# Order of the ScalarE work inside the projection loop: block evacuation, q/k deviations and GLA gate pre-activations

A Trainium2 kernel in raw Bass, reviewed for correctness before it was run.

## The reference

~~~python
import jax
import jax.numpy as jnp
from jax import lax
import numpy as np
D_MODEL = 1024
BATCH = 1
SEQ = 128
DEPTH = 2
DEC_BATCH = 1
DEC_SEQ = 512
PAST_LEN = 128
GRID_W = 64
EPS = 1e-6
ADA_CHUNKS = 6
GLA_W = D_MODEL // 4
GLA_DK = 64
GLA_DV = 64
GLA_HEADS = GLA_W // GLA_DV
GLA_RANK = 16
GLA_NORMALIZER = 16.0
GLA_CHUNK = 64
CONV_W = D_MODEL // 4
CONV_GROUPS = 4
CONV_K = 31
HEAD_DIM = 64
ATT_W = D_MODEL // 2
ATT_HEADS = ATT_W // HEAD_DIM
ATT_KV_HEADS = 2
ATT_GROUP = ATT_HEADS // ATT_KV_HEADS
Q_BLOCK = 128
ROPE_THETA = 10000.0
MIX_W = GLA_W + CONV_W + ATT_W
IN_SIZES = (GLA_HEADS * GLA_DK, GLA_HEADS * GLA_DK, GLA_W, GLA_W, GLA_RANK, GLA_RANK,
            CONV_W, CONV_W, ATT_W, ATT_KV_HEADS * HEAD_DIM, ATT_KV_HEADS * HEAD_DIM)
IN_COLS = sum(IN_SIZES)
PEER_HEADS = 8
PEER_NKEYS = 128
PEER_EXPERTS = PEER_NKEYS * PEER_NKEYS
PEER_DKEY = 128
PEER_TOPK = 16
TOKEN_BLOCK = 128
kernel_name = 'hymba_gla_conformer_gqa_peer_diffusion_step'
def rms_norm(x, g):
    xf = x.astype(jnp.float32)
    y = xf * lax.rsqrt(jnp.mean(xf * xf, axis=-1, keepdims=True) + EPS)
    return (y * g.astype(jnp.float32)).astype(x.dtype)
def group_layer_norm(u, g, b):
    bsz, t, ch = u.shape
    uf = u.astype(jnp.float32).reshape(bsz, t, CONV_GROUPS, ch // CONV_GROUPS)
    d = uf - jnp.mean(uf, axis=-1, keepdims=True)
    y = (d * lax.rsqrt(jnp.mean(d * d, axis=-1, keepdims=True) + EPS)).reshape(bsz, t, ch)
    return (y * g.astype(jnp.float32) + b.astype(jnp.float32)).astype(u.dtype)
def rope_axis(x, pos):
    m = x.shape[-1] // 2
    freqs = ROPE_THETA ** (-jnp.arange(m, dtype=jnp.float32) / m)
    ang = pos.astype(jnp.float32)[:, None] * freqs[None, :]
    cos = jnp.cos(ang)[None, :, None, :]
    sin = jnp.sin(ang)[None, :, None, :]
    xf = x.astype(jnp.float32)
    x1, x2 = xf[..., :m], xf[..., m:]
    return jnp.concatenate([x1 * cos - x2 * sin, x1 * sin + x2 * cos], axis=-1).astype(x.dtype)
def rope_2d(x):
    t = x.shape[1]
    rows = t // GRID_W
    pos = jnp.arange(rows * GRID_W)
    half = x.shape[-1] // 2
    return jnp.concatenate([rope_axis(x[..., :half], pos // GRID_W),
                            rope_axis(x[..., half:], pos % GRID_W)], axis=-1)
def attend(q, k, v):
    bsz, t = q.shape[:2]
    nb = t // Q_BLOCK
    qb = q.reshape(bsz, nb, Q_BLOCK, ATT_KV_HEADS, ATT_GROUP, HEAD_DIM).transpose(1, 0, 2, 3, 4, 5)
    def block(qi):
        s = jnp.einsum('bqkgd,bskd->bkgqs', qi, k).astype(jnp.float32)
        p = jax.nn.softmax(s, axis=-1).astype(v.dtype)
        return jnp.einsum('bkgqs,bskd->bqkgd', p, v)
    o = lax.map(block, qb)
    return o.transpose(1, 0, 2, 3, 4, 5).reshape(bsz, t, ATT_W)
def gla_chunk_scan(q, k, v, log_a, s0):
    bsz, t, nh, _ = q.shape
    n = t // GLA_CHUNK
    def chunks(z):
        return z.astype(jnp.float32).reshape(bsz, n, GLA_CHUNK, nh, z.shape[-1]).transpose(1, 0, 3, 2, 4)
    qc, kc, vc = chunks(q), chunks(k), chunks(v)
    bc = jnp.cumsum(chunks(log_a), axis=-2)
    lower = jnp.tril(jnp.ones((GLA_CHUNK, GLA_CHUNK), dtype=bool))
    def step(state, inp):
        qi, ki, vi, bi = inp
        q_dec = qi * jnp.exp(bi)
        k_dec = ki * jnp.exp(-bi)
        a = jnp.where(lower, jnp.einsum('bhid,bhjd->bhij', q_dec, k_dec), 0.0)
        o = jnp.einsum('bhij,bhje->bhie', a, vi) + jnp.einsum('bhid,bhde->bhie', q_dec, state)
        b_last = bi[:, :, -1, :]
        state = state * jnp.exp(b_last)[..., None] + jnp.einsum(
            'bhjd,bhje->bhde', ki * jnp.exp(b_last[:, :, None, :] - bi), vi)
        return state, o
    state, o = lax.scan(step, s0.astype(jnp.float32), (qc, kc, vc, bc))
    o = o.transpose(1, 0, 3, 2, 4).reshape(bsz, t, nh, v.shape[-1])
    return o.astype(q.dtype), state
def dwconv(u, w, b):
    ch = u.shape[-1]
    y = lax.conv_general_dilated(u, w[:, None, :].astype(u.dtype), (1,), [(CONV_K // 2, CONV_K // 2)],
                                 dimension_numbers=('NWC', 'WIO', 'NWC'), feature_group_count=ch)
    return y + b
def peer(h, wq, sub_keys, peer_u, peer_v):
    bsz, t, d = h.shape
    flat = h.reshape(-1, TOKEN_BLOCK, d)
    def block(xb):
        n = xb.shape[0]
        qry = (xb @ wq).reshape(n, PEER_HEADS, 2, PEER_DKEY // 2)
        s1 = jnp.einsum('nhd,hkd->nhk', qry[:, :, 0], sub_keys[:, 0]).astype(jnp.float32)
        s2 = jnp.einsum('nhd,hkd->nhk', qry[:, :, 1], sub_keys[:, 1]).astype(jnp.float32)
        v1, i1 = lax.top_k(s1, PEER_TOPK)
        v2, i2 = lax.top_k(s2, PEER_TOPK)
        cand = (v1[..., :, None] + v2[..., None, :]).reshape(n, PEER_HEADS, PEER_TOPK * PEER_TOPK)
        cidx = (i1[..., :, None] * PEER_NKEYS + i2[..., None, :]).reshape(n, PEER_HEADS, PEER_TOPK * PEER_TOPK)
        sc, pos = lax.top_k(cand, PEER_TOPK)
        idx = jnp.take_along_axis(cidx, pos, axis=-1)
        g = jax.nn.softmax(sc, axis=-1)
        act = jax.nn.gelu(jnp.einsum('nd,nhkd->nhk', xb, peer_u[idx]).astype(jnp.float32), approximate=False)
        w = (g * act).astype(xb.dtype)
        return jnp.einsum('nhk,nhkd->nd', w, peer_v[idx])
    return lax.map(block, flat).reshape(bsz, t, d)
def trunk_layer(x, cvec, p, l, ctx):
    bsz, t, _ = x.shape
    m = jax.nn.silu(cvec) @ p['ada_w'][l] + p['ada_b'][l]
    m = m.reshape(m.shape[:-1] + (1, ADA_CHUNKS, D_MODEL))
    shift1, scale1, gate1, shift2, scale2, gate2 = [m[..., i, :] for i in range(ADA_CHUNKS)]
    h = rms_norm(x, p['norm1_g'][l]) * (1 + scale1) + shift1
    proj = h @ p['w_in'][l]
    gq, gk, gv, gg, gaf, gab, cval, cgate, aq, ak, av = jnp.split(
        proj, np.cumsum(IN_SIZES)[:-1].tolist(), axis=-1)
    def heads(z, dh):
        return z.reshape(bsz, t, -1, dh)
    la_f = jax.nn.log_sigmoid((gaf @ p['gla_a_w_f'][l] + p['gla_a_b_f'][l]).astype(jnp.float32)) / GLA_NORMALIZER
    la_b = jax.nn.log_sigmoid((gab @ p['gla_a_w_b'][l] + p['gla_a_b_b'][l]).astype(jnp.float32)) / GLA_NORMALIZER
    qg = heads(gq, GLA_DK) * (GLA_DK ** -0.5)
    kg = heads(gk, GLA_DK)
    vg = heads(gv, GLA_DV)
    if ctx is None:
        s0_f = jnp.zeros((bsz, GLA_HEADS, GLA_DK, GLA_DV), jnp.float32)
        s0_b = s0_f
    else:
        s0_f, s0_b = ctx[2], ctx[3]
    o_f, s_f = gla_chunk_scan(qg, kg, vg, heads(la_f, GLA_DK), s0_f)
    o_b, s_b = gla_chunk_scan(jnp.flip(qg, 1), jnp.flip(kg, 1), jnp.flip(vg, 1),
                              jnp.flip(heads(la_b, GLA_DK), 1), s0_b)
    o_gla = rms_norm(o_f + jnp.flip(o_b, 1), p['gla_norm_g'][l]) * jax.nn.silu(heads(gg, GLA_DV))
    o_gla = o_gla.reshape(bsz, t, GLA_W)
    u = cval * jax.nn.sigmoid(cgate)
    u = dwconv(u, p['conv_w'][l], p['conv_b'][l])
    u = jax.nn.silu(group_layer_norm(u, p['conv_norm_g'][l], p['conv_norm_b'][l]))
    qa = rms_norm(heads(aq, HEAD_DIM), p['q_norm_g'][l])
    ka = rms_norm(heads(ak, HEAD_DIM), p['k_norm_g'][l])
    va = heads(av, HEAD_DIM)
    if ctx is None:
        keys, vals = ka, va
    else:
        qa = rope_2d(qa)
        keys = jnp.concatenate([ctx[0], rope_2d(ka)], axis=1)
        vals = jnp.concatenate([ctx[1], va], axis=1)
    qa = (qa * (HEAD_DIM ** -0.5)).reshape(bsz, t, ATT_KV_HEADS, ATT_GROUP, HEAD_DIM)
    o_att = attend(qa, keys, vals)
    mix = jnp.concatenate([o_gla, u, o_att], axis=-1) @ p['w_out'][l]
    x = x + gate1 * mix
    h2 = rms_norm(x, p['norm2_g'][l]) * (1 + scale2) + shift2
    x = x + gate2 * peer(h2, p['peer_wq'][l], p['peer_keys'][l], p['peer_u'][l], p['peer_v'][l])
    return x, ka, va, s_f.astype(x.dtype), s_b.astype(x.dtype)
def setup_inputs(seed: int = 0) -> dict:
    key = jax.random.key(seed)
    ks = jax.random.split(key, 32)
    def nrm(k, shape, s):
        return jax.random.normal(k, shape, jnp.float32) * s
    def gain(k, shape):
        return 1.0 + 0.02 * jax.random.normal(k, shape, jnp.float32)
    return {
        'x_prompt': nrm(ks[0], (BATCH, SEQ, D_MODEL), 1.0),
        'x_sample': nrm(ks[1], (DEC_BATCH, DEC_SEQ, D_MODEL), 1.0),
        'c': nrm(ks[2], (DEC_BATCH, D_MODEL), 1.0),
        'cache_k': nrm(ks[3], (DEC_BATCH, DEPTH, PAST_LEN, ATT_KV_HEADS, HEAD_DIM), 1.0),
        'cache_v': nrm(ks[4], (DEC_BATCH, DEPTH, PAST_LEN, ATT_KV_HEADS, HEAD_DIM), 1.0),
        'state_gla': nrm(ks[5], (DEC_BATCH, DEPTH, 2, GLA_HEADS, GLA_DK, GLA_DV), 1.0),
        'c_ctx': nrm(ks[6], (D_MODEL,), 1.0),
        'ada_w': nrm(ks[7], (DEPTH, D_MODEL, ADA_CHUNKS * D_MODEL), 0.5 * D_MODEL ** -0.5),
        'ada_b': nrm(ks[8], (DEPTH, ADA_CHUNKS * D_MODEL), 0.02),
        'norm1_g': gain(ks[9], (DEPTH, D_MODEL)),
        'norm2_g': gain(ks[10], (DEPTH, D_MODEL)),
        'w_in': nrm(ks[11], (DEPTH, D_MODEL, IN_COLS), D_MODEL ** -0.5),
        'gla_a_w_f': nrm(ks[12], (DEPTH, GLA_RANK, GLA_HEADS * GLA_DK), GLA_RANK ** -0.5),
        'gla_a_b_f': nrm(ks[13], (DEPTH, GLA_HEADS * GLA_DK), 0.02),
        'gla_a_w_b': nrm(ks[14], (DEPTH, GLA_RANK, GLA_HEADS * GLA_DK), GLA_RANK ** -0.5),
        'gla_a_b_b': nrm(ks[15], (DEPTH, GLA_HEADS * GLA_DK), 0.02),
        'gla_norm_g': gain(ks[16], (DEPTH, GLA_HEADS, GLA_DV)),
        'conv_w': nrm(ks[17], (DEPTH, CONV_K, CONV_W), CONV_K ** -0.5),
        'conv_b': nrm(ks[18], (DEPTH, CONV_W), 0.02),
        'conv_norm_g': gain(ks[19], (DEPTH, CONV_W)),
        'conv_norm_b': nrm(ks[20], (DEPTH, CONV_W), 0.02),
        'q_norm_g': gain(ks[21], (DEPTH, HEAD_DIM)),
        'k_norm_g': gain(ks[22], (DEPTH, HEAD_DIM)),
        'w_out': nrm(ks[23], (DEPTH, MIX_W, D_MODEL), MIX_W ** -0.5),
        'peer_wq': nrm(ks[24], (DEPTH, D_MODEL, PEER_HEADS * PEER_DKEY), D_MODEL ** -0.5),
        'peer_keys': nrm(ks[25], (DEPTH, PEER_HEADS, 2, PEER_NKEYS, PEER_DKEY // 2), (PEER_DKEY // 2) ** -0.5),
        'peer_u': nrm(ks[26], (DEPTH, PEER_EXPERTS, D_MODEL), D_MODEL ** -0.5),
        'peer_v': nrm(ks[27], (DEPTH, PEER_EXPERTS, D_MODEL), 0.5),
    }
def reference(x_prompt, x_sample, c, cache_k, cache_v, state_gla, c_ctx, ada_w, ada_b, norm1_g, norm2_g,
              w_in, gla_a_w_f, gla_a_b_f, gla_a_w_b, gla_a_b_b, gla_norm_g, conv_w, conv_b,
              conv_norm_g, conv_norm_b, q_norm_g, k_norm_g, w_out, peer_wq, peer_keys, peer_u, peer_v):
    p = {'ada_w': ada_w, 'ada_b': ada_b, 'norm1_g': norm1_g, 'norm2_g': norm2_g, 'w_in': w_in,
         'gla_a_w_f': gla_a_w_f, 'gla_a_b_f': gla_a_b_f, 'gla_a_w_b': gla_a_w_b, 'gla_a_b_b': gla_a_b_b,
         'gla_norm_g': gla_norm_g, 'conv_w': conv_w, 'conv_b': conv_b, 'conv_norm_g': conv_norm_g,
         'conv_norm_b': conv_norm_b, 'q_norm_g': q_norm_g, 'k_norm_g': k_norm_g, 'w_out': w_out,
         'peer_wq': peer_wq, 'peer_keys': peer_keys, 'peer_u': peer_u, 'peer_v': peer_v}
    x = x_prompt
    ks_, vs_, sts_ = [], [], []
    for l in range(DEPTH):
        x, k_l, v_l, sf_l, sb_l = trunk_layer(x, c_ctx, p, l, None)
        ks_.append(k_l)
        vs_.append(v_l)
        sts_.append(jnp.stack([sf_l, sb_l], axis=1))
    y_prompt = x
    new_cache_k = jnp.stack(ks_, axis=1)
    new_cache_v = jnp.stack(vs_, axis=1)
    new_state_gla = jnp.stack(sts_, axis=1)
    x = x_sample
    for l in range(DEPTH):
        ctx = (cache_k[:, l], cache_v[:, l], state_gla[:, l, 0], state_gla[:, l, 1])
        x, _, _, _, _ = trunk_layer(x, c, p, l, ctx)
    y_sample = x
    return (y_prompt, y_sample, new_cache_k, new_cache_v, new_state_gla)
_drawn_inputs = setup_inputs
def setup_inputs(seed=0):
    import zlib
    import numpy as np
    out = dict(_drawn_inputs(seed))
    spreads = {}
    factors = {'cache_k': 4.191,
     'cache_v': 3.635,
     'state_gla': 7.217,
     'norm2_g': 3.152,
     'gla_a_b_f': 8.0,
     'gla_a_b_b': 7.613,
     'gla_norm_g': 7.266,
     'conv_b': 5.72,
     'conv_norm_g': 7.351,
     'conv_norm_b': 7.608,
     'q_norm_g': 8.0,
     'k_norm_g': 3.31}
    for name, (base, spread) in spreads.items():
        noise = np.random.default_rng([zlib.crc32(name.encode()), seed]).standard_normal(out[name].shape)
        drawn = base * np.exp(spread * noise) if base else spread * noise
        out[name] = jnp.asarray(drawn.astype(out[name].dtype))
    for name, factor in factors.items():
        out[name] = (out[name] * factor).astype(out[name].dtype)
    return out
~~~

## The kernel before

This version passed the check below.

Parts that the change does not touch are left out, as marked.

~~~python
import numpy as np
import concourse.bass as bass
from concourse import mybir
from contextlib import ExitStack
F32 = mybir.dt.float32
U32 = mybir.dt.uint32
BF16 = mybir.dt.bfloat16
ALU = mybir.AluOpType
ACT = mybir.ActivationFunctionType
AX = mybir.AxisListType
P = 128
D = 1024
KT = D // P
DEPTH = 2
N_SAMPLE, N_PROMPT = 512, 128
NTOK = N_SAMPLE + N_PROMPT
NT = NTOK // P
NT_S = N_SAMPLE // P
CHUNK = 64
NCH = NTOK // CHUNK
TAPS = 31
PAD = TAPS // 2
EPS = 1e-6
NCOLS = 2336
GQ0, GK0, GV0, GG0, GA0, CV0, CG0, AQ0, AK0, AV0 = 0, 256, 512, 768, 1024, 1056, 1312, 1568, 2080, 2208
HEADS, TOPK, NKEYS = 8, 16, 128
EXPERTS = NKEYS * NKEYS
WRING = 3
RING = 8
DIAGS = 4
LIVE = 4
T = 40
C_ID, C_MEAN, C_ROT, C_DUP, C_MASK, C_COS, C_SIN, C_SCAN, C_IOTA, C_ONE, C_EYE2 = (
    0, 128, 256, 384, 640, 896, 1408, 1920, 2560, 2576, 2578)
C_END = 2642
HALF = P // 2
R_CB, R_CNG, R_CNB, R_GLG, R_ABF, R_ABB, R_QG, R_KG, R_END = 62, 64, 66, 68, 70, 72, 74, 75, 76
def group_of(t):
    return 0 if t < NT_S else 1
def build(nc, x_prompt, x_sample, c, cache_k, cache_v, state_gla, c_ctx, ada_w, ada_b, norm1_g, norm2_g,
          w_in, gla_a_w_f, gla_a_b_f, gla_a_w_b, gla_a_b_b, gla_norm_g, conv_w, conv_b,
# ... lines 42 to 44 left out
    with ctx:
        def sb(name, shape, dt=F32):
            return ctx.enter_context(nc.sbuf_tensor(name, shape, dt))
        def sem(name):
            return ctx.enter_context(nc.semaphore(name))
        CST = sb("constants", [P, C_END])
        X = sb("residual", [P, NT, D])
# ... lines 52 to 93 left out
        A = sb("arena", [P, 37680])
# ... lines 95 to 104 left out
        HT = at3(6144, KT, NTOK)
# ... lines 106 to 108 left out
        SQ = at(19456, NTOK)
        SD = at(20096, NTOK)
        RT = at(20736, N_SAMPLE)
        CK = at(21248, P)
        KC = at(21376, P)
        CV = at3(21504, 2, NTOK)
        CG = at3(22784, 2, NTOK)
        AQ = at3(24064, 4, NTOK)
        AK = at(26624, NTOK)
        GA = A[0:32, 27264:27904]
        GK = at3(27904, 2, NTOK)
        GQ = at3(29184, 2, NTOK)
        GG = at3(30464, 2, NTOK)
        UPW = N_SAMPLE + N_PROMPT + 4 * PAD
        UP = at3(31744, 2, UPW)
        VT = at3(33144, NT, 384)
        vec_rows = A[0:R_END, 24064:24192]
        CX = at3(11264, 2, NTOK)
        CVAL = at(12544, P)
        KOUT = at(12672, P)
        MIX = at3(6144, KT, NTOK)
        KTD = at3(16512, 2, 768)
        PR = at3(18432, 2, NTOK)
        PRT = at3(19712, 2, NTOK)
        OTOK = at(20992, 512)
        LZ = at3(21504, 4, NTOK)
        ST = [A[:, i:i + 1408].rearrange("p (s e) -> p s e", s=11) for i in (16384, 17792, 19200, 27904)]
        LA = at3(0, 4, NTOK)
        KK = LZ
        QD = at3(12800, 4, NTOK)
        KD = [at(i, NTOK) for i in (26624, 27264, 31744, 32384)]
        KKT = A[:, 35064:37624].rearrange("p (i t f) -> p i t f", i=4, t=NT)
        ATM = A[:, 25472:26496].rearrange("p (r h d i) -> p r h d i", r=2, h=2, d=2)
        OG = at3(21504, 2, NTOK)
        OSQ = at3(22784, 2, NTOK)
        OSD = at3(24064, 2, NTOK)
        CSQ = at3(2560, 2, NTOK)
        WOUT = [at3(0, 4, D), at3(12288, 4, D)]
        TMP = at(34168, D)
        gain2 = at(35192, D)
        xsq = at(11264, D)
        UR = at3(0, RING, D)
        VR = at3(8192, RING, D)
        WQ = at3(16384, KT, D)
        H2 = at3(26624, 2, D)
        H2T = at3(28672, KT, P)
        KRAW = at3(32000, HEADS, P)
        QT = at(29824, P)
        SCC = at3(29952, 2, NKEYS)
        SC2 = at3(30208, 2, NKEYS)
        CAND = at(30464, 256)
        CAND2 = at(30720, 256)
        OH = at(30976, 512)
        DG = at3(31488, DIAGS, HALF)
        KEYS = at3(24576, HEADS, 256)
        PS = ctx.enter_context(nc.psum_tensor("ps", [P, 8, 512], F32))
        PSF = PS[:, :, :].rearrange("p b n -> p (b n)")
# ... lines 166 to 169 left out
        S = {n: sem(n) for n in (
            "const_in", "cond_in", "x_in", "adab_in", "gain1_in", "gain2_in", "gate_in", "mod2_in", "vec_in",
            "wv_in", "ck_in", "misc_in", "st_in", "keys_in", "wq_in",
            "cond_zero", "cond_ready", "m_ps", "m_row_done", "mod_out", "mc_ps", "mc_done", "mc_ready",
            "ss_done", "ms_done", "sd_done", "h_ready", "ht_ps", "ht_act", "ht_dve", "vec_ps", "vec_ready", "proj_ps",
            "proj_ev", "vt_ps", "vt_ready", "kc_ps", "kc_ready", "sq_ready", "var_ps", "sd_ready", "n_ready",
            "rot_ps", "rope_done", "kout_ps", "kout_ready", "pad_ready",
            "dup_ps", "dup_ready", "s_ps", "nmax_ready", "p_ready", "pt_ps", "pt_act", "pt_dve", "o_ps", "o_ready",
# ... lines 178 to 204 left out
        PH = 3
# ... lines 206 to 208 left out
        BLOCKS = ([(CG[:, 0, :], P, CG0), (CV[:, 0, :], P, CV0), (CG[:, 1, :], P, CG0 + P), (CV[:, 1, :], P, CV0 + P)]
# ... lines 210 to 214 left out
        NB = len(BLOCKS)
        WIDE = 4
        CHUNKS = [(0, 512 * n) for n in range(WIDE, 12)] + [(1, 512 * n) for n in range(12)]
        NC = len(CHUNKS)
        COLS = range(8, 8 + WIDE)
        FIRST_MOD = 3
        def stored(n):
            return n - len([c for c in COLS if c < n])
        def in_project(b):
            return b - FIRST_MOD if FIRST_MOD <= b < NB else None
        IN_PROJECT = NB - FIRST_MOD
        def in_attention(i):
            n = IN_PROJECT + (i - 2) // 3
            return n if i >= 2 and i % 3 == 2 and n < NC else None
        DECAY_AT, EXP_AT, PRODUCT_AT = (12, 16, 23, 30), (16, 20, 27, 34), (20, 27, 34, 38)
        def part_at(i, table, parts):
# ... lines 231 to 234 left out
        scratch = nc.dram_tensor("modulation_rows", (DEPTH, 2, 6 * D), F32, kind="Internal").ap()
        UNITS = [(AK, R_KG)] + [(AQ[:, j, :], R_QG) for j in range(4)]
        NU = len(UNITS)
        STEPS = [(t, h) for t in range(NT) for h in range(8)]
        NS = len(STEPS)
        def keys_of(t):
            return (0, NTOK) if t < NT_S else (NTOK, P)
        def vals_of(t):
            return [VT[:, s, 256:384] for s in range(NT_S)] + [CVAL] if t < NT_S else [VT[:, NT_S, 256:384]]
        def updates():
            out = []
            for n in range(9):
                for i in range(4):
                    if i < 2:
                        ch = n if n < 7 else n + 1
                        out.append((i, ch, 10 if ch == 9 else ch + 1))
                    else:
                        ch = 7 - n if n < 7 else 16 - n
                        out.append((i, ch, 10 if ch == 8 else ch - 1))
            return out
        UPD = updates()
        NUPD = len(UPD)
        EARLY_TAPS = 18
        VBANK = (4, 5, 6)
        SEGS = ((0, N_SAMPLE, 0), (N_SAMPLE, N_PROMPT, N_SAMPLE + 2 * PAD))
        N_OUT = 10
        GROUPS = range(2)
        block = ctx.enter_context(nc.Block())
        @block.sync
        def _(sp):
# ... lines 265 to 285 left out
            def load_vectors(l):
# ... lines 287 to 297 left out
                sp.dma_start(CK, cache_k[0, l].rearrange("s h d -> s (h d)")).then_inc(S["ck_in"], 16)
            def load_rows(l, dst, first, rows, name):
                for g in GROUPS:
                    src = scratch[l, g, D * first:D * (first + rows)].rearrange("(r d) -> r d", r=rows)
                    sp.dma_start(dst[:, :, g, :], src.unsqueeze(0).to_broadcast([P, rows, D])).then_inc(S[name], 16)
            def start():
                for g, v in enumerate((c[0], c_ctx)):
# ... lines 305 to 320 left out
            def project(l):
# ... lines 322 to 325 left out
                sp.dma_start(w_v[:, :, 256:384], wi[:, :, AV0:AV0 + P]).then_inc(S["wv_in"], 16)
                for b in range(NB):
                    if b + WRING < NB:
                        sp.wait_ge(S["proj_ps"], NB * l + b + 1)
                        load_block(l, b + WRING)
                    if b == 0:
# ... lines 332 to 351 left out
            def gla(l):
                sp.wait_ge(S["st_zero"], 2 * (l + 1))
                for i in range(4):
                    for hb in range(2):
                        q = slice(64 * hb, 64 * hb + 64)
                        sp.dma_start(ST[i][q, 0 if i < 2 else 7, q],
                                     state_gla[0, l, i // 2, 2 * (i % 2) + hb]).then_inc(S["st_in"], 16)
                sp.wait_ge(S["st_ready"], NUPD * (l + 1))
# ... lines 360 to 387 left out
            for t in range(NT):
                sp.wait_ge(S["y_ready"], NT * (DEPTH - 1) + t + 1)
                dst = y_sample[0, P * t:P * t + P, :] if t < NT_S else y_prompt[0]
                sp.dma_start(dst, X[:, t, :]).then_inc(S["out_done"], 16)
            sp.wait_ge(S["out_done"], 16 * (N_OUT * DEPTH + NT))
        @block.gpsimd
        def _(pool):
# ... lines 395 to 398 left out
            for l in range(DEPTH):
# ... lines 400 to 404 left out
                pool.drain().then_inc(S["pad_ready"], 1)
                pool.wait_ge(S["proj_ev"], NB * l + 2)
                for o, n, q in SEGS:
                    pool.tensor_tensor(UP[:, 0, q + PAD:q + PAD + n], CV[:, 0, o:o + n], CG[:, 0, o:o + n], ALU.mult)
                for j in range(TAPS):
                    pool.drain()
                    w = vec[:, j:j + 1]
                    for o, n, q in SEGS:
                        src = UP[:, 0, q + j:q + j + n]
                        if j == 0:
                            pool.tensor_scalar(CX[:, 0, o:o + n], src, w, vec[:, R_CB:R_CB + 1], ALU.mult, ALU.add)
                        else:
                            pool.tensor_scalar(CV[:, 0, o:o + n], src, w, None, ALU.mult)
                    if j:
# ... lines 419 to 455 left out
        def _(pe):
# ... lines 457 to 509 left out
            def project(l):
# ... lines 511 to 515 left out
                pe.transpose(PS[:, 5, 0:P], CK, ident).then_inc(S["kc_ps"], 1)
                for t in range(0 if l else 2, NT):
                    h_transposes(l, t)
                pe.wait_ge(S["ht_act"], NT * l + NT)
# ... lines 520 to 522 left out
                def variance(u):
                    pe.wait_ge(S["sq_ready"], NU * l + u + 1)
                    if u:
                        pe.wait_ge(S["sd_ready"], NU * l + u)
                    wide(pair(0), mean_mat, SQ).then_inc(S["var_ps"], 1)
                def rotated(u):
                    pe.wait_ge(S["n_ready"], NU * l + u + 1)
                    if u:
                        pe.wait_ge(S["rope_done"], NU * l + u)
                    mm(PS[:, 2, :], rot_mat, UNITS[u][0][:, 0:N_SAMPLE]).then_inc(S["rot_ps"], 1)
                for b, (_, w, _c) in enumerate(BLOCKS):
                    pe.wait_ge(win_in[b % WRING], 16 * (len(range(b % WRING, NB, WRING)) * l + b // WRING + 1))
                    if b >= 2:
                        pe.wait_ge(S["proj_ev"], NB * l + b - 1)
                    for k in range(KT):
                        m = wide(pair(2 + b % 2)[0:w], win[b % WRING][:, k, 0:w], HT[:, k, :], k == 0, k == KT - 1)
                    m.then_inc(S["proj_ps"], 1)
                    if 0 <= b - 5 < NU:
                        variance(b - 5)
                    if 0 <= b - 7 < NU:
                        rotated(b - 7)
                    if 11 <= b < 15:
                        i = b - 11
                        if i == 0:
                            pe.wait_ge(S["misc_in"], 48 * (l + 1))
                            pe.wait_ge(S["sd_ready"], NU * (l + 1))
                            pe.wait_ge(S["proj_ev"], NB * l + 10)
                        else:
                            pe.wait_ge(S["z_ready"], 4 * l + i)
                        wide(pair(0), gla_w[:, i // 2, P * (i % 2):P * (i % 2) + P], GA).then_inc(S["z_ps"], 1)
                    if b == 13:
                        pe.wait_ge(S["rope_done"], NU * (l + 1))
                        pe.transpose(PS[:, 2, 0:P], AK[:, N_SAMPLE:NTOK], ident).then_inc(S["kout_ps"], 1)
                    if l == 0 and in_project(b) is not None:
                        mod_chunk(3, in_project(b))
            def attention(l):
# ... lines 559 to 568 left out
                def evacuated(i):
                    pe.wait_ge(S["pt_dve" if i % 2 else "pt_act"], NS // 2 * l + i // 2 + 1)
                def transposes(i):
                    pe.wait_ge(S["p_ready"], NS * l + i + 1)
# ... lines 573 to 587 left out
                def out_transposes(t):
# ... lines 589 to 595 left out
                    m.then_inc(S["ot_ps"], 1)
                pe.wait_ge(S["rope_done"], NU * (l + 1))
                pe.wait_ge(S["z_ready"], 4 * (l + 1))
                pe.wait_ge(S["kout_ready"], l + 1)
# ... lines 600 to 613 left out
                pe.wait_ge(S["wv_in"], 32 * (l + 1))
                pe.wait_ge(S["proj_ev"], NB * (l + 1))
                for t in range(NT - 2):
                    values_projection(t)
# ... lines 618 to 746 left out
                mix(2, 1)
                mix(3, 0)
                query(l, 1)
                mix(3, 1)
                mix(4, 0)
                key_scores(l, 1)
                mix(4, 1)
            def peer(l):
                pe.wait_ge(S["res_read"], NT * (l + 1))
                query(l, 2)
                key_scores(l, 2)
                for g in range(T):
                    t, h, n = g // HEADS, g % HEADS, T * l + g
                    if h == 0 and NT * l + t:
                        pe.wait_ge(S["acc_out"], NT * l + t)
                    if h == HEADS - 3 and t + 1 < NT:
                        tile_transposes(l, t + 1)
                    for k in range(0, TOPK, 2):
                        if g + 3 < T:
                            if k == 0:
                                query(l, g + 3)
                            if k == 6:
                                key_scores(l, g + 3)
                        pe.wait_ge(v_in[k % RING], n * 32 + 16 * (k // RING + 1))
                        pe.wait_ge(v_in[k % RING + 1], n * 32 + 16 * (k // RING + 1))
                        pe.wait_ge(S["diag_ready"], n * TOPK + k + 2)
                        for cc in range(2):
                            c = slice(512 * cc, 512 * cc + 512)
                            for turn in range(2):
                                for src in (slice(0, HALF), slice(HALF, P)):
                                    dst = slice(HALF, P) if (src.start == 0) == (turn == 1) else slice(0, HALF)
                                    m = mm(PS[dst, 4 * turn + cc, :], DG[src, (k + turn) % DIAGS, :],
                                           VR[src, (k + turn) % RING, c], h == 0 and k == 0,
                                           turn == 1 and h == HEADS - 1 and k == TOPK - 2)
                                if cc:
                                    m.then_inc(S["v_free"], 1)
                    if h == HEADS - 1:
                        pe.wait_ge(S["turned_out"], NT * l + t + 1)
                        for cc in range(2):
                            for dst in (slice(0, HALF), slice(HALF, P)):
                                m = mm(PS[dst, cc, :], ident[:, HALF - dst.start:P - dst.start],
                                       TMP[:, 512 * cc:512 * cc + 512], False, True)
                        m.then_inc(S["acc_ps"], 1)
            start()
            for l in range(DEPTH):
                project(l)
                attention(l)
                phase_end(pe, PH * l + 1)
                gla(l)
                phase_end(pe, PH * l + 2)
                out_project(l)
                peer(l)
                phase_end(pe, PH * l + 3)
        @block.scalar
        def _(act):
            st = Steps(act, "act")
            def start():
                act.wait_ge(S["cond_in"], 32)
                act.wait_ge(S["cond_zero"], 1)
                for group in GROUPS:
                    act.activation(cond_s[:, :, group], cond[:, group, :], ACT.Silu).then_inc(S["cond_ready"], 1)
                act.wait_ge(S["x_in"], 32)
            def mod_rows(bank, n):
                if n - 1 in COLS:
                    c = n - 1 - COLS[0]
                    act.wait_ge(S["mc_ps"], WIDE + c + 1)
                    act.activation(mod_col[:, 1, 4 * c:4 * c + 4, :],
                                   PS[:, bank, 256:264].rearrange("p (j g) -> p j g", j=4), ACT.Copy)\
                        .then_inc(S["mc_done"], 1)
                act.wait_ge(S["m_ps"], WIDE + n + 1)
                act.wait_ge(S["mod_out"], 64 * stored(n))
                act.activation(m_chunk, PS[:, bank, 0:P], ACT.Copy).then_inc(S["m_row_done"], 1)
            def project(l):
                for t in range(NT):
                    st.link(act.activation(hbuf[:, t % 2, :], X[:, t, :], ACT.Square, accum_out=sumsq[:, 0, t:t + 1]))
                act.sem_inc(S["ss_done"], 1)
                act.wait_ge(S["ms_done"], l + 1)
                act.activation(rms[:, 0:NT], rstd[:, 0:NT], ACT.Sqrt).then_inc(S["sd_done"], 1)
                def h_out(t):
                    act.wait_ge(S["mc_ready"], l + 1)
                    act.wait_ge(S["ht_ps"], NT * l + t + 1)
                    for k in range(KT // 2):
                        c = mod_col[:, l, :, group_of(t)]
                        m = act.activation(HT[:, k, P * t:P * t + P], pair(t % 2)[:, P * k:P * k + P], ACT.Identity,
                                           bias=c[:, k:k + 1], scale=c[:, KT + k:KT + k + 1])
                    m.then_inc(S["ht_act"], 1)
                def vectors_out():
                    act.wait_ge(S["vec_ps"], l + 1)
                    act.activation(vec[:, :], PS[:, 4, 0:R_END], ACT.Copy).then_inc(S["vec_ready"], 1)
                    act.wait_ge(S["kc_ps"], l + 1)
                    act.activation(KC, PS[:, 5, 0:P], ACT.Copy).then_inc(S["kc_ready"], 1)
                if l:
                    vectors_out()
                for t in range(2):
                    h_out(t)
                if l == 0:
                    vectors_out()
                for t in range(2, NT):
                    h_out(t)
                def square(u):
                    if u:
                        act.wait_ge(S["var_ps"], NU * l + u)
                    act.wait_ge(S["proj_ev"], NB * l + 4 + u + 1)
                    act.activation(SQ, UNITS[u][0], ACT.Square).then_inc(S["sq_ready"], 1)
                def deviation(u):
                    act.wait_ge(S["var_ps"], NU * l + u + 1)
                    if u:
                        act.wait_ge(S["n_ready"], NU * l + u)
                    act.activation(SD, pair(0)[:, 0:NTOK], ACT.Sqrt, bias=eps_c[:, 0:1]).then_inc(S["sd_ready"], 1)
                for b, (dst, w, _c) in enumerate(BLOCKS):
                    act.wait_ge(S["proj_ps"], NB * l + b + 1)
                    f = ACT.Sigmoid if b in (0, 2) else ACT.Silu if b >= NB - 2 else ACT.Copy
                    act.activation(dst, pair(2 + b % 2)[0:w, 0:NTOK], f).then_inc(S["proj_ev"], 1)
                    if 0 <= b - 6 < NU:
                        deviation(b - 6)
                    if 0 <= b - 4 < NU:
                        square(b - 4)
                    if b >= 12:
                        i = b - 12
                        col = (R_ABF if i < 2 else R_ABB) + i % 2
                        act.wait_ge(S["z_ps"], 4 * l + i + 1)
                        act.activation(LA[:, i, :], pair(0)[:, 0:NTOK], ACT.Identity, bias=vec[:, col:col + 1])\
                            .then_inc(S["z_ready"], 1)
                    if b == 14:
                        act.wait_ge(S["kout_ps"], l + 1)
                        act.activation(KOUT, PS[:, 2, 0:P], ACT.Copy).then_inc(S["kout_ready"], 1)
                    if l == 0 and in_project(b) is not None:
                        mod_rows(3, in_project(b))
            def attention(l):
                def softmax(i):
                    t, h = STEPS[i]
                    act.wait_ge(S["nmax_ready"], NS * l + i + 1)
                    if i >= 2:
                        act.wait_ge(S["pt_ps"], NS * l + i - 1)
                    if h == 0 and t >= 2:
                        act.wait_ge(S["o_ready"], NT * l + t - 1)
                    nk = keys_of(t)[1]
                    act.activation(PR[:, i % 2, 0:nk], pair(i % 2)[:, 0:nk], ACT.Exp, bias=nmax[:, i % 4:i % 4 + 1],
                                   scale=0.125, accum_out=psum_p[:, t % 2, h:h + 1]).then_inc(S["p_ready"], 1)
                def evacuate(i):
                    act.wait_ge(S["pt_ps"], NS * l + i + 1)
                    if i >= 2:
                        act.wait_ge(S["o_ps"], NS * l + i - 1)
                    nk = keys_of(STEPS[i][0])[1]
                    act.activation(PRT[:, i % 2, 0:nk], pair(2)[:, 0:nk], ACT.Copy).then_inc(S["pt_act"], 1)
                def out_evacuate(t):
                    act.wait_ge(S["ot_ps"], NT * l + t + 1)
                    act.activation(MIX[:, 4:8, P * t:P * t + P], PS[:, 7, :].rearrange("p (j n) -> p j n", j=4),
                                   ACT.Copy).then_inc(S["ot_ready"], 1)
                for kv in range(2):
                    act.wait_ge(S["dup_ps"], 2 * l + kv + 1)
                    act.activation(KTD[:, kv, :], pair(kv)[:, 0:768], ACT.Copy).then_inc(S["dup_ready"], 1)
                def values_out(t):
                    act.wait_ge(S["vt_ps"], NT * l + t + 1)
                    act.activation(VT[:, t, :], PS[:, VBANK[t % 3], 0:384], ACT.Copy).then_inc(S["vt_ready"], 1)
                for t in range(NT - 2):
                    values_out(t)
                act.wait_ge(S["z_ready"], 4 * (l + 1))
                for i in range(NS + 5):
                    if i == 2:
                        act.wait_ge(S["conv_done"], 2 * (l + 1))
                    if 2 <= i < 6:
                        st.link(act.activation(LZ[:, i - 2, :], LA[:, i - 2, :], ACT.Abs))
                    if 6 <= i < 10:
                        st.link(act.activation(LZ[:, i - 6, :], LZ[:, i - 6, :], ACT.Exp, scale=-1.0))
                    if i == 10:
                        act.activation(LZ[:, :, :], LZ[:, :, :], ACT.Ln, bias=1.0).then_inc(S["ln_done"], 1)
                    if part_at(i, EXP_AT, 3):
                        j, part = part_at(i, EXP_AT, 3)
                        if part == 0:
                            act.wait_ge(S["b_ready"], 4 * l + j + 1)
                            act.activation(QD[:, j, :], LA[:, j, :], ACT.Exp, scale=1 / 16)
                        elif part == 1:
                            act.activation(KD[j], LA[:, j, :], ACT.Exp, scale=-1 / 16)
                        else:
                            act.activation(KK[:, j, :], KK[:, j, :], ACT.Exp, scale=1 / 16).then_inc(S["ex_done"], 1)
                    if i == EXP_AT[3] + 3:
                        act.activation(e_last[:, :, :], e_last[:, :, :], ACT.Exp, scale=1 / 16)                            .then_inc(S["el_ready"], 1)
                    if i < NS:
                        softmax(i)
                    if i < 2:
                        values_out(NT - 2 + i)
                    if 2 <= i < NS + 2 and i % 2 == 0:
                        evacuate(i - 2)
                    if i >= 12 and i % 8 == 4:
                        out_evacuate((i - 12) // 8)
                    if l == 0 and in_attention(i) is not None:
                        mod_rows(7, in_attention(i))
            def gla(l):
                def keys_out(i):
                    act.wait_ge(S["kk_ps"], 4 * l + i + 1)
                    act.activation(KKT[:, i, :, :], zp(i)[:, 0:NTOK].rearrange("p (t f) -> p t f", t=NT), ACT.Copy)\
                        .then_inc(S["kk_ready"], 1)
                act.wait_ge(S["mod_out"], 64 * stored(NC))
                for i in range(2):
                    keys_out(i)
                for ct in range(2):
                    act.wait_ge(S["cx_cent"], 2 * l + ct + 1)
                    act.activation(CSQ[:, ct, :], CX[:, ct, :], ACT.Square).then_inc(S["cx_sq"], 1)
                for i in range(2, 4):
                    keys_out(i)
                for ct in range(2):
                    act.wait_ge(S["cx_var"], 2 * l + ct + 1)
                    act.activation(CSQ[:, ct, :], zp(ct)[:, 0:NTOK], ACT.Sqrt, bias=eps_c[:, 0:1])\
                        .then_inc(S["cx_sd"], 1)
                for ct in range(2):
                    act.wait_ge(S["cx_ready"], 2 * l + ct + 1)
                    act.activation(MIX[:, 2 + ct, :], CX[:, ct, :], ACT.Silu, bias=vec[:, R_CNB + ct:R_CNB + ct + 1])
                for hp in range(2):
                    act.wait_ge(S["og_ps"], 2 * NT * l + NT * (hp + 1))
                    act.activation(OG[:, hp, :], pair(hp)[:, 0:NTOK], ACT.Copy)
                    act.activation(OSQ[:, hp, :], pair(hp)[:, 0:NTOK], ACT.Square).then_inc(S["og_sq"], 1)
                for hp in range(2):
                    act.wait_ge(S["og_var"], 2 * l + hp + 1)
                    st.link(act.activation(OSD[:, hp, :], pair(hp)[:, 0:NTOK], ACT.Ln, bias=eps_c[:, 0:1]))
                    act.activation(OSD[:, hp, :], OSD[:, hp, :], ACT.Exp, scale=-0.5).then_inc(S["og_sd"], 1)
            def query_out(l, g):
                n = T * l + g
                act.wait_ge(S["q_ps"], n + 1)
                if n:
                    act.wait_ge(S["sc_ps"], n)
                act.activation(QT, PS[:, 6, 0:P], ACT.Copy).then_inc(S["q_ready"], 1)
            def scores_out(l, g):
                n = T * l + g
                act.wait_ge(S["sc_ps"], n + 1)
                if n:
                    act.wait_ge(S["sc_taken"], n)
                act.activation(SCC[:, :, :].rearrange("p a b -> p (a b)"), PS[:, 6, 128:384], ACT.Copy)\
                    .then_inc(S["sc_now"], 1)
            def gate_exp(l, g):
                n = T * l + g
                act.wait_ge(S["idx_ready"], n + 1)
                if n >= LIVE:
                    act.wait_ge(S["w_ready"], n - LIVE + 1)
# ... lines 981 to 985 left out
            def tile_out(l, t):
                for part in range(2):
                    act.wait_ge(S["h2t_ps"], 2 * (NT * l + t) + part + 1)
                    act.activation(H2T[:, 4 * part:4 * part + 4, :], PS[:, 7, :].rearrange("p (k n) -> p k n", k=4),
                                   ACT.Copy).then_inc(S["h2t_ready"], 1)
            def out_project(l):
                def square(t):
                    act.wait_ge(S["res_done"], NT * l + t + 1)
                    st.link(act.activation(xsq, X[:, t, :], ACT.Square, accum_out=sumsq[:, 1, t:t + 1]))
# ... lines 995 to 998 left out
                act.wait_ge(S["out_done"], 16 * N_OUT * (l + 1))
                square(0)
                deviation(0, 1, 0)
                act.wait_ge(S["keys_ps"], l + 1)
                act.wait_ge(S["keys_zero"], l + 1)
                kv = pair(2).rearrange("p (h k) -> p h k", h=HEADS)
                act.activation(KEYS[0:64, :, 0:128], kv[0:64], ACT.Copy)
                act.activation(KEYS[64:128, :, 128:256], kv[64:128], ACT.Copy).then_inc(S["keys_ready"], 1)
                tile_out(l, 0)
                query_out(l, 0)
                square(1)
                scores_out(l, 0)
                square(2)
                query_out(l, 1)
                scores_out(l, 1)
                gate_exp(l, 0)
                for t in (3, 4):
                    square(t)
                deviation(1, NT, 1)
            def peer(l):
# ... lines 1019 to 1023 left out
                for g in range(T):
# ... lines 1025 to 1028 left out
                    for k in range(TOPK):
# ... lines 1030 to 1036 left out
                        if n * TOPK + k >= DIAGS:
                            act.wait_ge(S["v_free"], n * TOPK + k + 1 - DIAGS)
                        act.activation(DG[:, k % DIAGS, :], eye2, ACT.Copy, scale=w_h[:, k:k + 1])\
                            .then_inc(S["diag_ready"], 1)
                    if g + 1 < T:
                        expert_gelu(l, g + 1)
                    if h == HEADS - 1:
                        act.wait_ge(S["v_free"], (n + 1) * TOPK)
                        if NT * l + t:
                            act.wait_ge(S["y_ready"], NT * l + t)
                        act.activation(TMP, pair(2), ACT.Copy).then_inc(S["turned_out"], 1)
                        act.wait_ge(S["acc_ps"], NT * l + t + 1)
                        act.activation(TMP, pair(0), ACT.Copy).then_inc(S["acc_out"], 1)
            start()
            for l in range(DEPTH):
# ... lines 1052 to 1060 left out
        def _(dve):
# ... lines 1062 to 1069 left out
            def project(l):
# ... lines 1071 to 1087 left out
                if l == 0:
# ... lines 1089 to 1096 left out
                    dve.wait_ge(S["gain1_in"], 16 * DEPTH)
                else:
                    dve.wait_ge(S["mc_done"], WIDE)
                scale = mod_col[:, l, KT:2 * KT, :]
# ... lines 1101 to 1106 left out
                def convolve(first, last):
                    for j in range(first, last):
                        w = vec[:, TAPS + j:TAPS + j + 1]
                        for o, n, q in SEGS:
                            st.after(st.n - 1)
                            src, dst = UP[:, 1, q + j:q + j + n], CX[:, 1, o:o + n]
                            if j == 0:
                                st.do(ts(dst, src, w, vec[:, R_CB + 1:R_CB + 2], ALU.mult, ALU.add))
                            else:
                                st.do(stt(dst, src, w, dst, ALU.mult, ALU.add))
                dve.wait_ge(S["pad_ready"], l + 1)
                dve.wait_ge(S["ht_ps"], NT * (l + 1))
                dve.wait_ge(S["proj_ev"], NB * l + 4)
                for o, n, q in SEGS:
                    st.do(tt(UP[:, 1, q + PAD:q + PAD + n], CV[:, 1, o:o + n], CG[:, 1, o:o + n], ALU.mult))
                convolve(0, EARLY_TAPS)
                for u, (src, g) in enumerate(UNITS):
                    dve.wait_ge(S["sd_ready"], NU * l + u + 1)
                    st.link(dve.reciprocal(SD, SD))
                    stt(src, src, vec[:, g:g + 1], SD, ALU.mult, ALU.mult).then_inc(S["n_ready"], 1)
                    dve.wait_ge(S["rot_ps"], NU * l + u + 1)
                    s5 = src[:, 0:N_SAMPLE]
                    st.do(tt(RT, PS[:, 2, :], sin_t, ALU.mult))
                    st.link(tt(s5, s5, cos_t, ALU.mult))
                    tt(s5, s5, RT, ALU.add).then_inc(S["rope_done"], 1)
                    dve.wait_ge(S["rope_done"], NU * l + u + 1)
                convolve(EARLY_TAPS, TAPS)
                dve.drain().then_inc(S["conv_done"], 1)
            def attention(l):
# ... lines 1136 to 1156 left out
                def decay(i, part):
# ... lines 1158 to 1168 left out
                    elif part == 2:
                        st.after(st.n)
                        st.do(dve.tensor_copy(e_last[:, i, :].unsqueeze(2), bch[:, :, CHUNK - 1:CHUNK]))
                        if i < 2:
                            st.do(tt(kch, total, bch, ALU.subtract))
                        else:
                            st.do(tt(kch, bch, lch, ALU.subtract))
                    else:
                        st.after(st.n)
                        if i < 2:
                            dve.tensor_copy(LA[:, i, :], b).then_inc(S["b_ready"], 1)
                        else:
                            tt(lch, total, kch, ALU.subtract).then_inc(S["b_ready"], 1)
                def decayed(i, part):
# ... lines 1183 to 1186 left out
                    elif part == 1:
                        st.do(tt(KD[i], GK[:, hp, :], KD[i], ALU.mult))
                    else:
                        st.do(tt(KK[:, i, :], GK[:, hp, :], KK[:, i, :], ALU.mult))
                for i in range(NS + 3):
# ... lines 1192 to 1378 left out
_INS = ['x_prompt', 'x_sample', 'c', 'cache_k', 'cache_v', 'state_gla', 'c_ctx', 'ada_w', 'ada_b', 'norm1_g',
        'norm2_g', 'w_in', 'gla_a_w_f', 'gla_a_b_f', 'gla_a_w_b', 'gla_a_b_b', 'gla_norm_g', 'conv_w', 'conv_b',
        'conv_norm_g', 'conv_norm_b', 'q_norm_g', 'k_norm_g', 'w_out', 'peer_wq', 'peer_keys', 'peer_u', 'peer_v']
_OUTS = [(1, 128, 1024), (1, 512, 1024), (1, 2, 128, 2, 64), (1, 2, 128, 2, 64), (1, 2, 2, 4, 64, 64)]
def kernel(**inputs):
# ... lines 1384 to 1389 left out
    for name in _INS:
        a = _np.ascontiguousarray(inputs[name])
        arrays[f"in_{name}"] = a
        args.append(nc.dram_tensor(f"in_{name}", a.shape, _mybir.dt.from_np(a.dtype), kind="ExternalInput").ap())
    arrays["in_consts"] = shape_constants()
    args.append(nc.dram_tensor("in_consts", (P, C_END), F32, kind="ExternalInput").ap())
    for i, shape in enumerate(_OUTS):
        args.append(nc.dram_tensor(f"out_{i}", shape, F32, kind="ExternalOutput").ap())
# ... lines 1398 to 1401 left out
~~~

## The change

In `project(l)` the scalar engine evacuates each projected block from PSUM, takes the square root of the q/k variance, squares the next unit, and copies the gate pre-activations out with a bias. The change puts `deviation(b - 6)` and the `LA` copy ahead of the wait for block `b`, since their inputs come from the tensor engine's previous trip. ScalarE then uses the time in which block `b` is still being multiplied. VectorE and the tensor engine receive `sd_ready` and `z_ready` sooner.

~~~diff
--- before.py
+++ after.py
@@ -853,21 +853,21 @@
                     if u:
                         act.wait_ge(S["n_ready"], NU * l + u)
                     act.activation(SD, pair(0)[:, 0:NTOK], ACT.Sqrt, bias=eps_c[:, 0:1]).then_inc(S["sd_ready"], 1)
                 for b, (dst, w, _c) in enumerate(BLOCKS):
-                    act.wait_ge(S["proj_ps"], NB * l + b + 1)
-                    f = ACT.Sigmoid if b in (0, 2) else ACT.Silu if b >= NB - 2 else ACT.Copy
-                    act.activation(dst, pair(2 + b % 2)[0:w, 0:NTOK], f).then_inc(S["proj_ev"], 1)
                     if 0 <= b - 6 < NU:
                         deviation(b - 6)
-                    if 0 <= b - 4 < NU:
-                        square(b - 4)
                     if b >= 12:
                         i = b - 12
                         col = (R_ABF if i < 2 else R_ABB) + i % 2
                         act.wait_ge(S["z_ps"], 4 * l + i + 1)
                         act.activation(LA[:, i, :], pair(0)[:, 0:NTOK], ACT.Identity, bias=vec[:, col:col + 1])\
                             .then_inc(S["z_ready"], 1)
+                    act.wait_ge(S["proj_ps"], NB * l + b + 1)
+                    f = ACT.Sigmoid if b in (0, 2) else ACT.Silu if b >= NB - 2 else ACT.Copy
+                    act.activation(dst, pair(2 + b % 2)[0:w, 0:NTOK], f).then_inc(S["proj_ev"], 1)
+                    if 0 <= b - 4 < NU:
+                        square(b - 4)
                     if b == 14:
                         act.wait_ge(S["kout_ps"], l + 1)
                         act.activation(KOUT, PS[:, 2, 0:P], ACT.Copy).then_inc(S["kout_ready"], 1)
                     if l == 0 and in_project(b) is not None:
~~~

## The check

The check is the build for the chip, then a run in the instruction-level simulator with its race detector on. The run must end, and the outputs must be finite and agree with the reference within bounds. The ways it can end:

A. it passes
B. a data race: two accesses to the same memory (SBUF, PSUM or DRAM) that nothing orders, a PSUM bank conflict among them
C. a semaphore race: a wait that different increments can meet, or an increment or clear that is not ordered with a wait and can change what the wait sees
D. deadlock or hang: instructions wait on each other for ever, whether the build finds the cycle, the simulator stops, or the run times out
E. NaN or inf turns up in an output or on the way
F. wrong values: finite, but they differ from the reference by more than the check allows
G. a read of memory that was never written or still holds another tile's data, or an access out of bounds
H. the build refuses the kernel: no space, an operand or instruction that the hardware rules do not allow, or a check of the builder such as low-precision accumulation
I. the chip stops the program with an error

## The review, before the run

The instructions and their semaphore totals are unchanged; only ScalarE's order moves. The risks are a wait cycle, or an ordering that came for free from `wait_ge(proj_ps, b+1)` standing first.

**Block numbers.** The 2336 columns less 384 value columns leave fifteen blocks of 128 and one of 32, so NB = 16. Units are blocks 4–8, GA is 9, and the gate copies fall at b = 12..15.

**Deadlock, deviations.**
- At trip b, `deviation(u)` with u = b-6 waits for `var_ps` u+1. PE issues `variance(u)` on its trip b-1.
- That PE trip needs `proj_ev` of b-2, `sq_ready` from ScalarE trip b-2 and `sd_ready` from trip b-1. All are earlier.
- `n_ready` ≥ u needs VectorE to normalise unit b-7, so unit b-8 must have its rotation. PE issues `rotated(b-8)` on trip b-1, which does not need block b evacuated.
- The first `n_ready` also waits for `convolve(0, EARLY_TAPS)`. That needs `pad_ready`, `ht_ps` and four evacuations, all available.
- `square(b-4)` waits for `variance(b-5)`, which needs `deviation(b-6)`. That deviation still precedes it.

**Deadlock, gates.** z(i) is issued on PE trip 11+i. z(0) needs `sd_ready` 5 (ScalarE trip 10) and `proj_ev` 10. Later ones need `z_ready` i from trip 11+i, which now comes before that trip's evacuation. ScalarE waits for z(i) on trip 12+i, after evacuating blocks 0..11+i. No cycle.

**Modulation at l = 0.** `mod_rows` stays at the trip's end, so ScalarE has already waited for PE's trip b-1 to finish. The early waits add no new PE dependency there.

**SD, SQ and pair(0).** Overwriting SD is held by `n_ready`, and SQ by `var_ps`. Within the loop, once `variance(0)` has written it, PE rewrites pair(0) only after `sd_ready` or `z_ready`. Projection uses pairs 2 and 3, rotation uses bank 2 and modulation bank 3, so the earlier reads meet no new writer.

**z_ready no longer implies the last evacuation.** Formerly `z_ready` 4(l+1) followed `proj_ev` 16(l+1); now it precedes it. PE's attention waits for `z_ready` and begins the key duplication, whose results ScalarE reads from pairs 0 and 1. Block 15 is still in pair 3, banks 6–7. The values projection into banks 4–6 has its own `pe.wait_ge(S["proj_ev"], NB * (l + 1))`. The bank 2 readers are covered by `rope_done` and `kout_ready`. Bank 3's last modulation read came after `z_ready` in both orders. ScalarE's own attention reads of `LA` stand behind its `act.wait_ge(S["z_ready"], 4 * (l + 1))`.

**LA against the weight ring.** This deserves the least trust, because the address of `win` is not shown. `LA[:, i]` may now be written while PE still reads block 12+i from `win[(12+i) % 3]`.
- LA covers columns 0..2560. Before the change `LA[:, 0]` was written after `proj_ps` 13, exactly when SP may load block 15 into slot 0, while slots 1 and 2 served blocks 13 and 14.
- The earlier version passed, so columns 0..640 hold no ring slot. A ring at 0..3072 is excluded.
- `w_v` is read in attention after LA is written, so it is not under LA either.
- HT ends at 11264 and SQ starts at 19456, a gap of 8192. That is exactly hbuf (2048) + w_v (3072) + three ring slots (3072), and three hidden lines stand there.
- That layout fits KTD at 16512 and QD at 12800. It keeps the ring clear of LA. An overlap of LA columns 1–3 with a slot would be a race, but looks unlikely.

**Semaphore races.** In the code shown, each affected semaphore has one incrementing engine, and its thresholds are unchanged.

**Numerics and reads.** Same operands, functions and biases. `vec` is ready long before b = 12. No new unwritten read.

Chances: A 0.82, B 0.10, C 0.01, D 0.04, E 0.005, F 0.015, G 0.005, H 0.003, I 0.002.

Forecast: A.

## The result

The version passed the check. It also gave the right result on a Trainium2 chip.

## An earlier try

An earlier version of this change deadlocked:

~~~text
DeadlockException: Deadlock detected!
simulate(): machine quiescent with 21 timeline(s) still parked — deadlock:
  core 0 I-11668: parked on DeviceAcquire { device: Engine { engine: PE, component: WAIT_STAGE }, role: OTHER, parts: DeviceParts { mask: 65535, mode: 0 } }
  core 0 I-11668: parked on SemWait { wait: SyncWait { sync_type: semaphore, id: 140, ant_name: Some("sd_ready"), wait_mode: sem_ge_imm, wait_value: Some(3), wait_reg: None }, receive_overhead_ns: 29 }
  core 0 I-11669: parked on DeviceAcquire { device: Engine { engine: PE, component: WAIT_STAGE }, role: OTHER, parts: DeviceParts { mask: 65535, mode: 0 } }
  core 0 I-11671: parked on DeviceAcquire { device: Engine { engine: PE, component: WAIT_STAGE }, role: OTHER, parts: DeviceParts { mask: 65535, mode: 0 } }
  core 0 I-11673: parked on DeviceAcquire { device: Engine { engine: PE, component: WAIT_STAGE }, role: OTHER, parts: DeviceParts { mask: 65535, mode: 0 } }
  core 0 I-161: parked on SemWait { wait: SyncWait { sync_type: semaphore, id: 117, ant_name: Some("m_ps"), wait_mode: sem_ge_imm, wait_value: Some(10), wait_reg: None }, receive_overhead_ns: 0 }
[cut]
~~~

From that version to this one:

~~~diff
--- before.py
+++ after.py
@@ -533,30 +533,30 @@
                 for b, (_, w, _c) in enumerate(BLOCKS):
                     pe.wait_ge(win_in[b % WRING], 16 * (len(range(b % WRING, NB, WRING)) * l + b // WRING + 1))
                     if b >= 2:
                         pe.wait_ge(S["proj_ev"], NB * l + b - 1)
                     for k in range(KT):
                         m = wide(pair(2 + b % 2)[0:w], win[b % WRING][:, k, 0:w], HT[:, k, :], k == 0, k == KT - 1)
                     m.then_inc(S["proj_ps"], 1)
                     if 0 <= b - 5 < NU:
                         variance(b - 5)
-                    if 0 <= b - 8 < NU:
-                        rotated(b - 8)
+                    if 0 <= b - 7 < NU:
+                        rotated(b - 7)
                     if 11 <= b < 15:
                         i = b - 11
                         if i == 0:
                             pe.wait_ge(S["misc_in"], 48 * (l + 1))
                             pe.wait_ge(S["sd_ready"], NU * (l + 1))
                             pe.wait_ge(S["proj_ev"], NB * l + 10)
                         else:
                             pe.wait_ge(S["z_ready"], 4 * l + i)
                         wide(pair(0), gla_w[:, i // 2, P * (i % 2):P * (i % 2) + P], GA).then_inc(S["z_ps"], 1)
-                    if b == 14:
+                    if b == 13:
                         pe.wait_ge(S["rope_done"], NU * (l + 1))
                         pe.transpose(PS[:, 2, 0:P], AK[:, N_SAMPLE:NTOK], ident).then_inc(S["kout_ps"], 1)
                     if l == 0 and in_project(b) is not None:
                         mod_chunk(3, in_project(b))
             def attention(l):
                 def scores(i):
                     t, h = STEPS[i]
                     if i >= 2:
                         pe.wait_ge(S["p_ready"], NS * l + i - 1)
@@ -848,32 +848,32 @@
                         act.wait_ge(S["var_ps"], NU * l + u)
                     act.wait_ge(S["proj_ev"], NB * l + 4 + u + 1)
                     act.activation(SQ, UNITS[u][0], ACT.Square).then_inc(S["sq_ready"], 1)
                 def deviation(u):
                     act.wait_ge(S["var_ps"], NU * l + u + 1)
                     if u:
                         act.wait_ge(S["n_ready"], NU * l + u)
                     act.activation(SD, pair(0)[:, 0:NTOK], ACT.Sqrt, bias=eps_c[:, 0:1]).then_inc(S["sd_ready"], 1)
                 for b, (dst, w, _c) in enumerate(BLOCKS):
-                    act.wait_ge(S["proj_ps"], NB * l + b + 1)
-                    f = ACT.Sigmoid if b in (0, 2) else ACT.Silu if b >= NB - 2 else ACT.Copy
-                    act.activation(dst, pair(2 + b % 2)[0:w, 0:NTOK], f).then_inc(S["proj_ev"], 1)
                     if 0 <= b - 6 < NU:
                         deviation(b - 6)
-                    if 0 <= b - 4 < NU:
-                        square(b - 4)
                     if b >= 12:
                         i = b - 12
                         col = (R_ABF if i < 2 else R_ABB) + i % 2
                         act.wait_ge(S["z_ps"], 4 * l + i + 1)
                         act.activation(LA[:, i, :], pair(0)[:, 0:NTOK], ACT.Identity, bias=vec[:, col:col + 1])\
                             .then_inc(S["z_ready"], 1)
-                    if b == 15:
+                    act.wait_ge(S["proj_ps"], NB * l + b + 1)
+                    f = ACT.Sigmoid if b in (0, 2) else ACT.Silu if b >= NB - 2 else ACT.Copy
+                    act.activation(dst, pair(2 + b % 2)[0:w, 0:NTOK], f).then_inc(S["proj_ev"], 1)
+                    if 0 <= b - 4 < NU:
+                        square(b - 4)
+                    if b == 14:
                         act.wait_ge(S["kout_ps"], l + 1)
                         act.activation(KOUT, PS[:, 2, 0:P], ACT.Copy).then_inc(S["kout_ready"], 1)
                     if l == 0 and in_project(b) is not None:
                         mod_rows(3, in_project(b))
             def attention(l):
                 def softmax(i):
                     t, h = STEPS[i]
                     act.wait_ge(S["nmax_ready"], NS * l + i + 1)
                     if i >= 2:
~~~

## Which parts matter

Each of these was run through the same check:

- the change without its part at lines 857 to 863 (from `act.wait_ge(S["proj_ps"], NB * l + b + 1)`) of the kernel before: failed with a data race ("RaceCondition: Single-core race (core 0) / WRITE(arena) without proper synchronization with prior op WRITE(arena) which is Activation instruction #31, but this WRITE is only synchronized with Activation instructions through #30. / Prior Instruction I-23149 : ACT Activation wait:S[proj_ps]>=1 out=[dt.float32@arena_set+22784:[[37680, 128], [1, 640]]] in=[dt.float32@ps_set+2048:[[4096, 128], [1, 640]], 0, 1, 0] func=ActivationFunctionType.Sigmoid  update:S[proj_ev]++1")
- the change without its part at lines 870 to 870 (from `if b == 14:`) of the kernel before: deadlocked ("DeadlockException: Deadlock detected! / simulate(): machine quiescent with 54 timeline(s) still parked — deadlock: /   core 0 I-11341: parked on DeviceAcquire { device: Engine { engine: PE, component: WAIT_STAGE }, role: OTHER, parts: DeviceParts { mask: 65535, mode: 0 } }")

## Why

The change moves instructions on ScalarE only. The version passed, so the race detector raised nothing against the new order. What follows is why the code supports that.

**Deviations ahead of the evacuation.** On ScalarE trip b, `deviation(b - 6)` waits for `var_ps`, raised by `variance(b - 6)` on PE trip b-1. It also waits with `act.wait_ge(S["n_ready"], NU * l + u)`. VectorE normalises unit u-1 only after `dve.wait_ge(S["rot_ps"], NU * l + u + 1)` for unit u-2. PE issues that rotation by `rotated(b - 7)` on its own trip u+5 = b-1. PE trip b-1 itself waits for `proj_ev` up to block b-3, and through `sq_ready` it needs block b-2. Nothing needed comes from the evacuation now placed behind.

**How narrow that is.** The earlier try had `rotated(b - 8)` and the old ScalarE order, and deadlocked.
- On PE trip 8 the code order was the matmuls, `variance(3)`, then `rotated(0)`.
- On ScalarE trip 8 it was the evacuation, then `deviation(2)`.
- `variance(3)` waits for `sd_ready` 3, which matches the printed `wait_value: Some(3)`. `deviation(2)` waits for `n_ready` 2. VectorE reaches unit 1 only after `rot_ps` 1, and `rotated(0)` stands behind the blocked `variance(3)`.
- The printed `m_ps` wait for 10 fits. By the count in `mod_rows`, WIDE + n + 1 = 10 gives n = 5, and that chunk is issued at the end of PE trip 8. ScalarE's own wait for it stands behind `deviation(2)`, so I-161 may belong to another engine.

The kernel before has the same ScalarE order as the try, with `rotated(b - 7)`, and passed. In the code shown, the fault of the try was therefore the rotation's lag and not the ScalarE order. Its key-output step, on trip 14 instead of 13, lies beyond the point where PE stuck.

**Gate copies.** PE issues gate i on trip 11+i, and ScalarE reads it on trip 12+i. Gate i > 0 waits for `z_ready` i, raised on ScalarE trip 11+i. Within the loop, once `variance(0)` has written it, `pair(0)` is rewritten only after `sd_ready` or `z_ready`. Projection uses pairs 2 and 3.

**`z_ready` now precedes the last evacuation.** Values projection writes banks 4 to 6, where late blocks were. It keeps its own `pe.wait_ge(S["proj_ev"], NB * (l + 1))`.

**Why `square(b - 4)` stays behind.** It waits for `proj_ev` 4 + u + 1 = b + 1, which the evacuation of block b raises on the same engine. Placed in front, ScalarE would wait for itself. Not run.

**The two runs with a part left out.** They show that the two halves form one move.
- Without lines 857 to 863 the old evacuation remains beside the new one. The race names `S[proj_ps]>=1`, a Sigmoid and offset 22784. That is `CG[:, 0, :]`, block 0 of layer 0, which the code then writes twice; the wait between is on `proj_ps` and does not order the second write after the first.
- Without the insertion at line 870 nothing in the code shown increments `proj_ev`. In code order PE's trip 2 waits for 1, and the evacuation that should raise it is gone. The printed text shows PE parked but names no semaphore.

Neither run tests the new order by itself.

**Not settled.** The columns of `win` and `hbuf` are not shown, so the separation of `LA` from the weight ring rests on the clean run. The engine of I-161 and the ScalarE and VectorE waits in the deadlock are not printed. The chain between them is read from code. No run shown gives a time, so any gain is unproven.

## On a chip

This version also gave the right result on a Trainium2 chip; the number of runs and inputs is not shown. The Trainium skill's page on PSUM says two engines in one bank and quadrant at once raise an error and can spoil data; the `sd_ready` and `z_ready` waits in the code keep PE's later writes of `pair(0)` behind ScalarE's reads whatever the timing.

## The review in hindsight

The forecast was right. The step that decided it was following `n_ready` through VectorE back to PE: "unit b-8 must have its rotation. PE issues `rotated(b-8)` on trip b-1, which does not need block b evacuated." The deadlock of the earlier try lies on that same chain, one trip later, so this was the place to work out with numbers.

The check that `z_ready` no longer implies the last evacuation was also needed. It was closed by a quoted wait.

The review gave least trust to the weight ring under `LA`. That was fair, since its address is not shown and the printed code cannot settle it. It closed the rotation chain correctly but did not count its slack. Counting it would have shown that a lag of one more trip puts `rotated(0)` behind `variance(3)` and closes a cycle. It also did not say why `square(b - 4)` had to stay behind the evacuation, though its wait for `proj_ev` b + 1 shows it.

## What to carry to other kernels

When work is moved within a software-pipelined loop, write each wait as a trip number of the engine that raises it, and follow chains through a third engine. Count how many trips of slack remain: here one more trip of lag in the rotation deadlocked, under the old ScalarE order. A move is a deletion and an insertion together: with only the insertion, the detector reported a race between two writes, by the code two evacuations of block 0 by one engine, and with only the deletion the run deadlocked.
